# A change to a kernel

A Trainium2 kernel in raw Bass. Each change is traced through the code before it is run; then its result is given, and at the end why.

## The inputs

From the reference program:

~~~python
D_MODEL = 1024
BATCH = 1
SEQ = 256
DEPTH = 2
HEAD_DIM = 64
ATTN_Q_HEADS = 8
ATTN_KV_HEADS = 2
ATTN_GROUP = ATTN_Q_HEADS // ATTN_KV_HEADS
WINDOW = 128
ATTN_BLOCK = 128
ROPE_THETA = 10000.0
ATTN_WIDTH = ATTN_Q_HEADS * HEAD_DIM
KV_WIDTH = ATTN_KV_HEADS * HEAD_DIM
CONV_WIDTH = D_MODEL // 2
SHORT_CONV_K = 3
HY_SPLITS = (ATTN_WIDTH, KV_WIDTH, KV_WIDTH, CONV_WIDTH, CONV_WIDTH, CONV_WIDTH)
HY_IN_WIDTH = sum(HY_SPLITS)
HY_OUT_WIDTH = ATTN_WIDTH + CONV_WIDTH
GLA_HEADS = 4
GLA_KEY_DIM = D_MODEL // 2
GLA_VAL_DIM = D_MODEL
GLA_DK = GLA_KEY_DIM // GLA_HEADS
GLA_DV = GLA_VAL_DIM // GLA_HEADS
GLA_GATE_RANK = 16
GLA_GATE_NORMALIZER = 16.0
GLA_CHUNK = 64
GLA_SPLITS = (GLA_KEY_DIM, GLA_KEY_DIM, GLA_VAL_DIM, GLA_GATE_RANK, GLA_VAL_DIM)
GLA_IN_WIDTH = sum(GLA_SPLITS)
D_FF = 2816
FFN_CONV_K = 3
PLE_DIM = 256
MAX_POS_OFFSET = 1024
N_EVEN = (DEPTH + 1) // 2
N_ODD = DEPTH // 2
RMS_EPS = 1e-6
DEPTH_2 = 1
GRID_W = 64
CTX_LEN = 256
N_HEADS = 8
def setup_inputs(seed=0):
    out = dict(first_inputs(seed))
    for name, value in second_inputs(seed + 1).items():
        if name != "x":
            out[name + "_2"] = value
    return out
def setup_inputs(seed=0):
    import zlib
    import numpy as np
    out = dict(_drawn_inputs(seed))
    spreads = {}
    factors = {'ffn_conv_b': 3.039,
     'ple_norm': 5.294,
     'hy_q_norm': 8.0,
     'hy_k_norm': 8.0,
     'hy_sinks': 6.737,
     'gla_gate_bias': 3.573,
     'gla_o_norm': 3.01,
     'ctx_2': 8.0,
     'c_ctx_2': 4.755,
     'b_mod_2': 5.035,
     'norm1_g_2': 8.0,
     'q_norm_g_2': 8.0,
     'k_norm_g_2': 8.0,
     'conv_dw_b_2': 33.122,
     'conv_ln_g_2': 52.065,
     'conv_ln_b_2': 50.977,
     'norm2_g_2': 8.0,
     'ffn_dw_b_2': 23.77,
     'final_g_2': 9.025}
    for name, (base, spread) in spreads.items():
        noise = np.random.default_rng([zlib.crc32(name.encode()), seed]).standard_normal(out[name].shape)
        drawn = base * np.exp(spread * noise) if base else spread * noise
        out[name] = __import__('jax').numpy.asarray(drawn.astype(out[name].dtype))
    for name, factor in factors.items():
        out[name] = (out[name] * factor).astype(out[name].dtype)
    return out
~~~

## The kernel

This version passes the check below. Parts that the changes do not touch are left out, as marked.

~~~python
from contextlib import ExitStack
import numpy as np
import concourse.bass as bass
from concourse import mybir
from concourse.alu_op_type import AluOpType as ALU
ACT = mybir.ActivationFunctionType
F32 = mybir.dt.float32
F32R = mybir.dt.float32r
I32 = mybir.dt.int32
AX_X = mybir.AxisListType.X
P = 128
S = 256
NT = S // P
D = 1024
KC = D // P
FF = 2816
FC = FF // P
FP = FC // 2
# ... lines 19 to 29 left out
FFN_TILES = 3 * FP
# ... lines 31 to 35 left out
MIX = PLE1 + 5
MIX_AO, MIX_CO, MIX_OUT = MIX + 18, MIX + 22, MIX + 24
FFN2 = MIX + 28
# ... lines 39 to 67 left out
HY_UNITS = {5: (0, 1), 6: (2, 3), 7: (4, 5), 8: (6, 7)}
MIX_UNITS = {MIX + 9: (0, 1), MIX + 11: (2, 3), MIX + 12: (4, 5, 6), MIX + 13: (7, 8), MIX + 14: (9, 10),
# ... lines 70 to 74 left out
        self.count, self.per, self.turn = {}, {}, None
    def take(self, sem, k=1):
        self.count[sem.name] = self.count.get(sem.name, 0) + k
        return self.now(sem)
# ... lines 79 to 83 left out
        self.turn, self.per, self.start = turn, {s.name: k for s, k in per.items()}, dict(self.count)
# ... lines 85 to 89 left out
        self.turn, self.per = None, {}
def program(nc, stream, mod_stream, params_d, consts_d, up_d, x_d, p_d, ctx_d, pos_d, out_d):
    ctx = ExitStack()
    with ctx:
# ... lines 94 to 108 left out
        a_hi = sb("a_hi", [P, KC, S], F32R)
        a_lo = sb("a_lo", [P, KC, S], F32R)
        h_hi = sb("h_hi", [P, 2, S], F32R)
        h_lo = sb("h_lo", [P, 2, S], F32R)
# ... lines 113 to 117 left out
        hidden = sb("hidden", [P, 2, S])
# ... lines 119 to 131 left out
            def take(name, shape, dt=F32):
                t = sb(name, shape, dt, at=at[0])
                at[0] += 4 * int(np.prod(shape[1:]))
                return t
# ... lines 136 to 140 left out
        small = shared("small", [P, 2, 8, 2])
        mixer = at_s[0]
        over, _ = region(ffn_at)
        e_sb = [over(f"e_sb{i}", [P, 2, S]) for i in range(2)]
# ... lines 145 to 180 left out
        on = [over(f"on{i}", [P, 2, S]) for i in range(4)]
# ... lines 182 to 194 left out
        c_hi = mx("c_hi", [P, KC, S], F32R)
        c_lo = mx("c_lo", [P, KC, S], F32R)
# ... lines 197 to 211 left out
        G, U, M0, M1, D0 = 0, 1, 2, 3, 4
# ... lines 213 to 225 left out
        hi_ready = sem("hi_ready")
        lo_ready = sem("lo_ready")
        tile_used = sem("tile_used")
# ... lines 229 to 251 left out
        hhi_ready = sem("hhi_ready")
        h_ready = sem("h_ready")
# ... lines 254 to 268 left out
        att_e = sem("att_e")
        att_p = sem("att_p")
# ... lines 271 to 318 left out
        FFN_TURNS = FP - 2
        block = ctx.enter_context(nc.Block())
        @block.sync
        def _(sp):
            sp.dma_start(x, x_d).then_inc(x_in, 16)
            sp.dma_start(con[:, 0:EARLY_CONSTS], consts_d[:, 0:EARLY_CONSTS]).then_inc(con_in, 16)
            def load(n, turn=None):
                slot = n % SLOTS
                if n >= SLOTS:
                    sp.wait_ge(lo_ready, n - SLOTS + 1 if turn is None else turn * SLOTS + (n - SLOTS + 1))
                src = stream[n] if turn is None else stream[bass.ds(turn * SLOTS + n, 1)].rearrange("a p c -> (a p) c")
                sp.dma_start(landing[slot], src).then_inc(landed[slot], 16)
            def load_mod(m, turn=None):
                if not (turn is None and m == 0):
                    sp.wait_ge(mod_taken, m if turn is None else turn + m)
# ... lines 334 to 336 left out
            def load_ffn(first, m):
                for n in range(first, first + 5):
                    load(n)
                turns = FFN_TURNS
# ... lines 341 to 378 left out
        def _(act):
# ... lines 380 to 383 left out
            def split_hi(n, turn=None):
                if n >= TILES:
                    return
                at = (lambda k, per: k) if turn is None else (lambda k, per: turn * per + k)
                act.wait_ge(landed[n % SLOTS], at(16 * (n // SLOTS + 1), 16))
                if n >= SLOTS:
                    act.wait_ge(tile_used, at(n - SLOTS + 1, SLOTS))
                nc.scalar.activation(w_hi[n % SLOTS], landing[n % SLOTS], ACT.Copy).then_inc(hi_ready, 1)
            def results(n, turn=None):
                act.wait_ge(tile_used, n + 1 if turn is None else turn * SLOTS + (n + 1))
            def freed(n):
                return [(bank_free[b], t.take(bank_free[b])) for b in banks_of(n)]
            def inverse_root(dst, src, scale, sem_):
                act.wait_ge(act_done, own(nc.scalar.activation(dst, src, ACT.Ln, bias=c_("eps"), scale=scale)))
                nc.scalar.activation(dst, dst, ACT.Exp, scale=-0.5).then_inc(sem_, 1)
            def norm_squares(src, ready):
                for j in range(4):
                    if ready:
                        act.wait_ge(*ready[j])
# ... lines 403 to 418 left out
            def out_hi(dst, src, scale=1.0):
                nc.scalar.activation(dst, src, ACT.Copy, scale=scale).then_inc(y_hi_ready, 1)
            def ffn(first, conv, func, both):
                at = PARAMS[conv][0]
                tap = 2 if both else 1
                def base(bank, dst, pair, turn, up):
                    for j in range(2):
                        off = at + 4 * (FC * up + 2 * pair + j)
                        col = lambda k: (par[:, off + k:off + k + 1] if turn is None
                                         else par[:, bass.ds(turn * 8 + (off + k), 1)])
                        nc.scalar.activation(dst[:, j, :], banks[bank][:, j, :], ACT.Identity, bias=col(3),
                                             scale=col(tap)).then_inc(conv_base, 1)
                def gate(pair, n, turn):
                    results(n, turn)
                    base(G, gate_c, pair, turn, 0)
                    t.take(bank_free[G])
                def up(pair, n, turn):
                    results(n, turn)
                    if both:
                        base(U, up_c, pair, turn, 1)
                        t.take(bank_free[U])
                    else:
                        nc.scalar.activation(up_c, banks[U], ACT.Copy).then_inc(bank_free[U], 1)
# ... lines 442 to 472 stand in the diff
                results(first - 1)
                nc.scalar.activation(h_hi, p_sb, ACT.Copy).then_inc(hhi_ready, 1)
                norm(x, ready, a_hi)
                split_hi(first + 2)
                tokens = []
                for c in range(4):
                    n = first + 1 + c
                    split_hi(n + 2)
# ... lines 481 to 501 left out
            def attend_copy(u):
# ... lines 503 to 505 left out
                nc.scalar.activation(pt_sb[u % 2], banks[D0 + 2 + u % 2].rearrange("p a (b c) -> p (a b) c", c=P),
                                     ACT.Copy).then_inc(att_pt, 1)
            def attend_copy_part(u, blocks):
# ... lines 509 to 511 left out
                nc.scalar.activation(pt_sb[u % 2][:, 0:blocks, :],
                                     banks[D0 + 2 + u % 2].rearrange("p a (b c) -> p (a b) c", c=P)[:, 0:blocks, :],
                                     ACT.Copy).then_inc(att_pt, 1)
# ... lines 515 to 526 left out
            def hy_unit(i):
                if i in (6, 10):
                    tt = (i - 6) // 4
                    act.wait_ge(att_o, 4 * (tt + 1))
                    nc.scalar.activation(hy_o[:, :, P * tt:P * tt + P],
                                         banks[M0].rearrange("p a (b c) -> p (a b) c", c=P),
                                         ACT.Copy).then_inc(hy_o_ready, 1)
                if 1 <= i < 9:
                    attend_copy_part(i - 1, 2 * (1 + (i - 1) // 4))
                if i < 8:
                    tt = i // 4
                    w = P * (tt + 1)
                    act.wait_ge(att_m, t.take(att_m))
                    for g in range(2):
                        nc.scalar.activation(e_sb[i % 2][:, g, 0:w], s_sb[i % 2][:, g, 0:w], ACT.Exp,
                                             bias=small[:, i % 2, 1, g:g + 1], scale=HY_SCALE,
                                             accum_out=small[:, i % 2, 2, g:g + 1])
                    nc.scalar.activation(small[:, i % 2, 5, :], small[:, i % 2, 4, :], ACT.Exp).then_inc(att_e, 1)
            def hy_post(n):
                results(n)
                bank = banks[n % 2]
                freed(n)
                if n < HY_KV:
                    head_square(n, bank)
                    nc.scalar.activation(hy_q[:, 2 * n:2 * n + 2, :], bank, ACT.Copy).then_inc(bank_free[n % 2], 1)
                elif n == HY_KV:
                    head_square(2, bank[:, 0:1, :])
                    nc.scalar.activation(hy_k, bank[:, 0, :], ACT.Copy)
                    nc.scalar.activation(hy_v, bank[:, 1, :].rearrange("p (a b) -> p a b", a=NT),
                                         ACT.Copy).then_inc(bank_free[n % 2], 1)
                elif n < HY_CX:
                    j = n - HY_CC
                    nc.scalar.activation(hy_cc[:, 2 * j:2 * j + 2, :], bank, ACT.Copy).then_inc(bank_free[n % 2], 1)
# ... lines 560 to 615 left out
            for n in range(GLA, GLA_OUT):
                split_hi(n + 2)
                if n == GLA + 1:
                    act.wait_ge(glr_ready, 1)
                    nc.scalar.activation(glr, banks[M0][0:16, 0, :], ACT.Copy).then_inc(glr_copied, 1)
# ... lines 621 to 651 left out
            def mix_post(n):
# ... lines 653 to 655 left out
                if j == 0:
                    head_square(0, banks[G])
                    nc.scalar.activation(mk[:, :, S:2 * S], banks[G], ACT.Copy).then_inc(bank_free[G], 1)
                    head_square(1, banks[U])
                    nc.scalar.activation(mk[:, :, 0:S], banks[U], ACT.Copy).then_inc(bank_free[U], 1)
                elif j == 1:
                    nc.scalar.activation(mv[:, 2:4, :], banks[G], ACT.Copy).then_inc(bank_free[G], 1)
                    nc.scalar.activation(mv[:, 0:2, :], banks[U], ACT.Copy).then_inc(bank_free[U], 1)
# ... lines 664 to 666 left out
                elif 6 <= j < 10:
                    head_square(j, banks[b])
                    nc.scalar.activation(mq[:, 2 * j - 12:2 * j - 10, :], banks[b], ACT.Copy).then_inc(bank_free[b], 1)
# ... lines 670 to 674 left out
            def mix_unit(i):
# ... lines 676 to 681 left out
                if i < 16:
                    act.wait_ge(att_m, t.take(att_m))
                    nc.scalar.activation(e_sb[i % 2], banks[D0 + i % 2], ACT.Exp, bias=small[:, i % 2, 1, 0:1],
                                         scale=MIX_SCALE, accum_out=small[:, i % 2, 2, 0:1]).then_inc(att_e, 1)
# ... lines 686 to 689 left out
            for n in range(MIX, MIX_OUT):
# ... lines 691 to 704 left out
                if n == MIX_AO + 1:
                    act.wait_ge(lm_ready, 1)
                    nc.scalar.activation(hrt[:, 0, :], banks[M0][:, 0, :], ACT.Copy, scale=1.0 / 512).then_inc(mu_ready, 1)
                    act.wait_ge(cen_ready, 1)
                    nc.scalar.activation(lsq, acc, ACT.Square).then_inc(lsq_ready, 1)
                if n == MIX_AO + 2:
# ... lines 711 to 717 left out
                    nc.scalar.activation(l_hi, lsq, ACT.Copy).then_inc(lhi_ready, 1)
# ... lines 719 to 731 left out
        def _(dve):
# ... lines 733 to 737 left out
            def chain(ins):
                dve.wait_ge(dve_done, own(ins))
            def split_lo(n, turn=None):
                if n >= TILES:
                    return
                dve.wait_ge(hi_ready, n + 1 if turn is None else turn * SLOTS + (n + 1))
                k = n % SLOTS
                v.tensor_tensor(w_lo[k], landing[k], w_hi[k].bitcast(F32), ALU.subtract).then_inc(lo_ready, 1)
            def results(n, turn=None):
                dve.wait_ge(tile_used, n + 1 if turn is None else turn * SLOTS + (n + 1))
            def freed(n):
                return [(bank_free[b], t.take(bank_free[b])) for b in banks_of(n)]
            def norm(src, gain, hi=None, lo=None, bias=None):
                dve.wait_ge(rt_ready, t.take(rt_ready))
                for k in range(KC + 1):
                    if k < KC:
                        v.scalar_tensor_tensor(nrm[:, k, :], src[:, k, :], gain(k), rstd, ALU.mult,
                                               ALU.mult).then_inc(nf_ready if hi is not None else out_ready, 1)
# ... lines 756 to 764 left out
            def residual(n, j):
                results(n)
                freed(n)
                v.tensor_tensor(x[:, 2 * j:2 * j + 2, :], x[:, 2 * j:2 * j + 2, :], banks[n % 2],
                                ALU.add).then_inc(bank_free[n % 2], 1)
            def out_lo(dst, src, hi):
                dve.wait_ge(y_hi_ready, t.take(y_hi_ready))
                v.tensor_tensor(dst, src, hi.bitcast(F32), ALU.subtract).then_inc(y_ready, 1)
            def ffn(first, conv, both, add):
                at = PARAMS[conv][0]
                def rest(bank, dst, pair, turn, up):
# ... lines 776 to 778 left out
                    for step, (tap, late, early) in enumerate(taps):
                        for j in range(2):
                            off = at + 4 * (FC * up + 2 * pair + j) + tap
                            w = par[:, off:off + 1] if turn is None else par[:, bass.ds(turn * 8 + off, 1)]
                            if step:
                                dve.wait_ge(dve_done, done[j])
                            out = dst[:, j, late:S - early]
                            ins = v.scalar_tensor_tensor(out, banks[bank][:, j, early:S - late], w, out,
                                                         ALU.mult, ALU.add)
                            if step and j:
                                ins.then_inc(bank_free[bank], 1)
                            else:
                                done.append(own(ins))
                def gate(pair, turn):
                    rest(G, gate_c, pair, turn, 0)
                    t.take(bank_free[G])
                def up(pair, turn):
                    if both:
                        rest(U, up_c, pair, turn, 1)
                    t.take(bank_free[U])
# ... lines 799 to 820 stand in the diff
                    pair_steps(2, first + 5, turn)
# ... lines 822 to 829 stand in the diff
            def add_plain(j):
                v.tensor_tensor(x[:, 2 * j:2 * j + 2, :], x[:, 2 * j:2 * j + 2, :], banks[D0 + j],
                                ALU.add).then_inc(res_ready, 1)
                t.take(res_ready)
            def add_gated(j):
                for c in range(2):
                    k = 2 * j + c
                    ins = v.scalar_tensor_tensor(x[:, k, :], banks[D0 + j][:, c, :], mod[:, 40 + k, 0:1],
                                                 x[:, k, :], ALU.mult, ALU.add)
# ... lines 839 to 843 left out
            def ple(first, layer, after=None):
                dve.wait_ge(hhi_ready, t.take(hhi_ready))
                v.tensor_tensor(h_lo, p_sb, h_hi.bitcast(F32),
                                ALU.subtract).then_inc(h_ready, 1)
# ... lines 848 to 857 left out
            def gated(n, c):
# ... lines 859 to 862 left out
                v.tensor_tensor(x[:, 2 * c:2 * c + 2, :], x[:, 2 * c:2 * c + 2, :], sig,
                                ALU.add).then_inc(res_ready, 1)
                t.take(res_ready)
            def head_norm(raw, gain):
                c = raw.shape[1]
                dve.wait_ge(hrt_ready, t.take(hrt_ready))
                v.scalar_tensor_tensor(raw, raw, gain, hrt[:, 0:c, :], ALU.mult, ALU.mult).then_inc(hn_ready, 1)
            def rotate(raw, cos, sin):
# ... lines 871 to 873 left out
                v.tensor_tensor(r, banks[D0][:, 0:c, :], sin.unsqueeze(1).broadcast_to([P, c, S]),
                                ALU.mult).then_inc(hrot_used, 1)
# ... lines 876 to 878 left out
                v.tensor_tensor(raw, raw, r, ALU.add).then_inc(rope_ready, 1)
            dve.wait_ge(x_in, 16)
            dve.wait_ge(par_in, 16)
            norm(x, lambda k: p_("mix_norm0", k), a_hi, a_lo)
            split_lo(0)
            split_lo(1)
            dve.wait_ge(pos_in, 16)
            chain(v.tensor_copy(posf, pos))
            chain(v.tensor_scalar(ang, posf, c_("inv_freq"), None, ALU.mult))
            chain(v.tensor_scalar(turns_of, ang, 1.0 / TWO_PI, ROUND, ALU.mult, ALU.add))
            chain(v.tensor_scalar(turns_of, turns_of, ROUND, None, ALU.subtract))
            for part in TURN_PARTS:
                chain(v.scalar_tensor_tensor(ang, turns_of, -part, ang, ALU.mult, ALU.add))
            v.tensor_scalar(rope_sin, ang, PI_IN, -PI_IN, ALU.min, ALU.max).then_inc(angle_ready, 1)
            chain(v.tensor_scalar(ang, ang, float(np.float32(np.pi / 2)), None, ALU.add))
            chain(v.tensor_scalar(turns_of, ang, PI_IN, -float(np.float32(TWO_PI)), ALU.is_gt, ALU.mult))
            chain(v.tensor_tensor(ang, ang, turns_of, ALU.add))
# ... lines 896 to 904 stand in the diff
                    chain(v.tensor_tensor(sm[:, 6, :], sm[:, 2, :], sm[:, 5, :], ALU.add))
                    chain(v.reciprocal(sm[:, 3, :], sm[:, 6, :]))
                    for g in range(2):
                        e = e_sb[u % 2][:, g, 0:w]
                        ins = v.tensor_scalar(e, e, sm[:, 3, g:g + 1], None, ALU.mult)
                        if g:
# ... lines 911 to 916 stand in the diff
                    s, sm = s_sb[i % 2][:, :, 0:w], small[:, i % 2]
                    dve.wait_ge(att_s, t.take(att_s))
                    v.tensor_tensor(s, banks[D0 + i % 2][:, :, 0:w],
                                    c_("window", 2 * P - w, w).unsqueeze(1).broadcast_to([P, 2, w]),
                                    ALU.add).then_inc(att_masked, 1)
                    dve.wait_ge(att_masked, t.take(att_masked))
                    chain(v.tensor_reduce(sm[:, 0, :], s, AX_X, ALU.max))
                    sinks = p_("sinks", 2 * c, 2)
                    chain(v.scalar_tensor_tensor(sm[:, 0, :], sm[:, 0, :], HY_SCALE, sinks, ALU.mult, ALU.max))
                    chain(v.tensor_scalar(sm[:, 1, :], sm[:, 0, :], -1.0, None, ALU.mult))
                    v.tensor_tensor(sm[:, 4, :], sinks, sm[:, 1, :], ALU.add).then_inc(att_m, 1)
            def hy_post(n):
                f = freed(n)
                b, bank = n % 2, banks[n % 2]
                if HY_CC <= n < HY_CX:
                    cc_tokens.extend(f)
                elif HY_CX <= n < HY_CB:
# ... lines 934 to 937 left out
                    v.tensor_tensor(hy_z[:, pair, :], hy_cc[:, pair, :], bank, ALU.mult).then_inc(bank_free[b], 1)
                    dve.wait_ge(conv_base, t.take(conv_base, 2))
                    for back in (1, 2):
                        for c in (2 * j, 2 * j + 1):
# ... lines 942 to 944 left out
                            own(v.scalar_tensor_tensor(out, hy_z[:, c, 0:S - back], p_("hy_conv", 3 * c + 2 - back),
                                                       out, ALU.mult, ALU.add))
                elif n >= HY_CB:
# ... lines 948 to 951 left out
                    v.tensor_tensor(hy_y[:, pair, :], hy_y[:, pair, :], bank, ALU.mult).then_inc(bank_free[b], 1)
            cc_tokens = []
            for n in range(HY_OUT):
                split_lo(n + 2)
                if n:
                    hy_post(n - 1)
                if 3 <= n <= 5:
                    if n == 3:
                        dve.wait_ge(table_ready, 2)
                    rotate(hy_raw[n - 3], rope_cos, rope_sin)
                if 2 <= n <= 4:
# ... lines 963 to 968 stand in the diff
                k = slice(4 + 2 * j, 6 + 2 * j)
                out_lo(a_lo[:, k, :], hy_y[:, 2 * j:2 * j + 2, :], a_hi[:, k, :])
            for i in (8, 9, 10):
                hy_unit(i)
            for tt in range(NT):
                cols = slice(P * tt, P * tt + P)
                out_lo(a_lo[:, 0:4, cols], hy_o[:, :, cols], a_hi[:, 0:4, cols])
            for n in range(HY_OUT, FFN0):
                if n > HY_OUT:
                    split_lo(n + 2)
# ... lines 979 to 981 left out
            norm(x, lambda k: p_("ffn_norm0", k), a_hi, a_lo)
            ffn(FFN0, "conv0", True, add_plain)
            ple(PLE0, 0)
            norm(x, lambda k: p_("mix_norm1", k), a_hi, a_lo)
            chain(v.memset(ones4, 1.0))
            def distance(level):
# ... lines 988 to 992 left out
                v.tensor_tensor(dl[level % 2].rearrange("p a (b c) -> p (a b) c", c=2 * half), src,
                                src[:, :, half - 1:half].broadcast_to([P, blocks, 2 * half]),
                                ALU.subtract).then_inc(dl_ready, 1)
# ... lines 996 to 1034 left out
            for h in range(4):
# ... lines 1036 to 1041 left out
                v.tensor_tensor(on[h], on[h], gog[:, 2 * h:2 * h + 2, :], ALU.mult).then_inc(on_ready, 1)
# ... lines 1043 to 1050 left out
            norm(x, lambda k: p_("ffn_norm1", k), a_hi, a_lo)
            ffn(FFN1, "conv1", True, add_plain)
            def context_norm():
                dve.wait_ge(mod_done, MOD_TILES)
                chain(v.tensor_tensor(mod, banks[M1].rearrange("p a b -> p (a b)")[:, 0:2 * MOD_OUT]
                                      .rearrange("p (a b) -> p a b", b=2),
                                      p_("b_mod", 0, MOD_OUT).unsqueeze(2).broadcast_to([P, MOD_OUT, 2]), ALU.add))
                for which in range(2):
                    done = own(v.scalar_tensor_tensor(scale1[:, which, :], mod[:, 8:16, which], 1.0, p_("norm1", 0, 8),
                                                      ALU.add, ALU.mult))
                dve.wait_ge(dve_done, done)
                norm(cx, lambda k: scale1[:, 1, k:k + 1], c_hi, c_lo, lambda k: mod[:, k, 1:2])
            ple(PLE1, 1, context_norm)
            norm(x, lambda k: scale1[:, 0, k:k + 1], a_hi, a_lo, lambda k: mod[:, k, 0:1])
            own(v.memset(mh[:, :, 0:pad], 0.0))
# ... lines 1066 to 1081 stand in the diff
                    chain(v.tensor_reduce(sm[:, 0, 0:1], banks[D0 + i % 2].rearrange("p a b -> p (a b)"), AX_X, ALU.max))
                    v.tensor_scalar(sm[:, 1, 0:1], sm[:, 0, 0:1], -MIX_SCALE, None, ALU.mult).then_inc(att_m, 1)
            conv_done = [0] * DVE_CONV
            def conv_taps(a, b):
                for tap in range(a, b):
                    for c in range(DVE_CONV):
                        if tap > 1:
                            dve.wait_ge(dve_done, conv_done[c])
                        ins = v.scalar_tensor_tensor(acc[:, c, :], mh[:, c, tap:tap + S], p_("dw", 31 * c + tap),
                                                     acc[:, c, :], ALU.mult, ALU.add)
# ... lines 1092 to 1095 left out
            def mix_post(n):
                freed(n)
                j, b = n - MIX, n % 2
                if j in (4, 5):
                    pair = slice(2 * j - 8, 2 * j - 6)
                    dve.wait_ge(bank_free[b], t.now(bank_free[b]))
                    v.scalar_tensor_tensor(mh[:, pair, pad:pad + S], (gate_c, up_c)[j % 2], 1.0, ma[:, pair, :],
                                           ALU.add, ALU.mult).then_inc(mh_ready, 1)
                if 18 <= j < 22:
                    results(n)
                    pair = mg[:, 2 * j - 36:2 * j - 34, :]
                    v.scalar_tensor_tensor(pair, pair, 1.0, banks[b], ALU.add, ALU.mult).then_inc(bank_free[b], 1)
                if j >= 22:
                    results(n)
                    for b in (G, U):
                        c = 2 * (j - 22) + b
                        pair = mg[:, KC + 2 * c:KC + 2 * c + 2, :]
                        v.scalar_tensor_tensor(pair, pair, 1.0, banks[b], ALU.add, ALU.mult).then_inc(bank_free[b], 1)
                        dve.wait_ge(bank_free[b], t.now(bank_free[b]))
                        v.tensor_tensor(pair, pair, mg[:, 2 * c:2 * c + 2, :], ALU.add).then_inc(mixed, 1)
            def mix_lo(pair):
                for j in (pair, pair + 1):
                    k = slice(2 * j, 2 * j + 2)
                    dve.wait_ge(y_hi_ready, t.take(y_hi_ready))
                    v.scalar_tensor_tensor(a_lo[:, k, :], mg[:, KC + 2 * j:KC + 2 * j + 2, :], 0.5,
                                           a_hi[:, k, :].bitcast(F32), ALU.mult, ALU.subtract).then_inc(y_ready, 1)
            for n in range(MIX, MIX_OUT):
                split_lo(n + 2)
# ... lines 1124 to 1129 left out
                    head_norm(groups[HEAD_STEPS[j]], gains[HEAD_STEPS[j]])
                for i in MIX_UNITS.get(n, ()):
                    mix_unit(i)
                if n == MIX_AO:
                    mix_unit(18)
                if j == 6:
# ... lines 1136 to 1141 stand in the diff
                if n == MIX_AO + 2:
                    dve.wait_ge(lrt_ready, 1)
                    v.tensor_tensor(acc, acc, hrt[:, 1:2, :].broadcast_to([P, 4, S]), ALU.mult).then_inc(ln_n_ready, 1)
                    dve.wait_ge(lhi_ready, 1)
                    v.tensor_tensor(l_lo, lsq, l_hi.bitcast(F32), ALU.subtract).then_inc(l_ready, 1)
                if n == MIX_CO + 1:
# ... lines 1148 to 1150 left out
            def gated_residual(n, j):
                results(n)
                freed(n)
                for c in range(2):
                    k = 2 * j + c
                    ins = v.scalar_tensor_tensor(x[:, k, :], banks[n % 2][:, c, :], mod[:, 16 + k, 0:1], x[:, k, :],
                                                 ALU.mult, ALU.add)
# ... lines 1158 to 1171 left out
        def _(pool):
            def modulation(m, both, turn=None):
                at = lambda k: k if turn is None else turn + k
                if not (turn is None and m == 0):
                    pool.wait_ge(mod_added, at(m))
                pool.wait_ge(mod_landed, at(m + 1) * 16)
                for which in range(1 + both):
                    scale = silu_c[:, :, which:which + 1].broadcast_to([P, KC, 256])
                    ins = nc.gpsimd.tensor_tensor(mod_mul[which], mod_raw, scale, ALU.mult)
                    ins.then_inc(mod_taken if which == both else pool_half, 1)
                pool.wait_ge(mod_taken, at(m + 1))
                for k in (4, 2, 1):
                    for which in range(1 + both):
                        a = mod_mul[which]
                        dst = a[:, 0:k, :] if k > 1 else mod_sum[:, which:which + 1, :]
                        if k == 1 and which == 0 and not (turn is None and m == 0):
                            pool.wait_ge(mod_done, at(m))
                        ins = nc.gpsimd.tensor_tensor(dst, a[:, 0:k, :], a[:, k:2 * k, :], ALU.add)
                        if which == both:
                            ins.then_inc((mod_four, mod_two, mod_added)[(4, 2, 1).index(k)], 1)
                    if k > 1:
                        pool.wait_ge((mod_four, mod_two)[(4, 2).index(k)], at(m + 1))
# ... lines 1194 to 1199 left out
            for level in range(1, 9):
# ... lines 1201 to 1208 left out
                nc.gpsimd.tensor_tensor(gkp[k], gk, dl[k], ALU.mult).then_inc(qk_ready, 1)
# ... lines 1210 to 1213 left out
            for c in range(DVE_CONV, 4):
                for tap in range(31):
                    tmp = mtmp[tap % 2]
                    dst = tmp if tap else acc[:, c, :]
                    nc.gpsimd.tensor_scalar(dst, mh[:, c, tap:tap + S], p_("dw", 31 * c + tap),
                                            p_("dw_b", c) if tap == 0 else None, ALU.mult,
                                            *([ALU.add] if tap == 0 else [])).then_inc(pool_done, 1)
                    done += 1
                    if tap:
                        pool.wait_ge(pool_done, done)
                        nc.gpsimd.tensor_tensor(acc[:, c, :], acc[:, c, :], tmp, ALU.add).then_inc(pool_done, 1)
# ... lines 1225 to 1228 left out
        def _(pe):
# ... lines 1230 to 1233 left out
            def use(bank, sem_, k=1):
                if bank in reader:
                    pe.wait_ge(*reader[bank])
                reader[bank] = (sem_, t.take(sem_, k))
            def open_tile(n, turn=None):
                pe.wait_ge(lo_ready, n + 1 if turn is None else turn * SLOTS + (n + 1))
# ... lines 1240 to 1248 left out
            def columns(n, src_hi=None, src_lo=None, ready=None, order=range(KC), bank=None, out=2, begin=True,
                        end=True, middle=None):
                src_hi, src_lo = (a_hi, a_lo) if src_hi is None else (src_hi, src_lo)
                b = banks[banks_of(n)[0] if bank is None else bank]
                s = n % SLOTS
                last = len(order) - 1
                steps = [(i, k, j) for i, k in enumerate(order) for j in range(out)]
                if not ready:
                    steps.sort(key=lambda step: step[2])
                for i, k, j in steps:
                    if ready and j == 0:
                        ready(i)
                    if middle and (i, j) == (0, 1):
                        middle()
                    col = slice(256 * k + P * j, 256 * k + P * j + P)
                    ins = three(b[:, j, :], w_hi[s][:, col], w_lo[s][:, col], src_hi[:, k, :], src_lo[:, k, :],
                                begin and i == 0 and (j == 0 or not ready), end and i == last)
                return ins
            def columns_part(n, j, order, begin):
                s = n % SLOTS
                for i, k in enumerate(order):
                    col = slice(256 * k + P * j, 256 * k + P * j + P)
                    ins = three(banks[n % 2][:, j, :], w_hi[s][:, col], w_lo[s][:, col], a_hi[:, k, :], a_lo[:, k, :],
                                begin and i == 0 and j == 0, not begin and i == len(order) - 1)
                return ins
            def tokens_major(n, bank, src_hi, src_lo, col, width, base=0):
                s = n % SLOTS
                flat = banks[bank].rearrange("p a b -> p (a b)")
# ... lines 1277 to 1280 left out
                        cols = slice(P * tt, P * tt + P)
                        mm(out, src_hi[:, k, cols], w_hi[s][:, at], start=(k == 0), stop=False, skip_group_check=True)
                        mm(out, src_hi[:, k, cols], w_lo[s][:, at], start=False, stop=False, skip_group_check=True)
                        ins = mm(out, src_lo[:, k, cols], w_hi[s][:, at], start=False, stop=(k == KC - 1),
                                 skip_group_check=True)
                return ins
# ... lines 1287 to 1299 stand in the diff
                if last and not first:
                    ins.then_inc(d_ready, 1)
                    ins = mm(banks[M0][:, 0, 0:2], c_("ones"), c_("ones", 0, 2), start=True, stop=True)
                ins.then_inc(tile_used, 1)
            def norm_ready(i):
                pe.wait_ge(n_ready, t.take(n_ready))
# ... lines 1306 to 1312 left out
            def modulation(m, turn=None):
                pe.wait_ge(mod_added, m + 1 if turn is None else turn + (m + 1))
                flat = banks[M1].rearrange("p a b -> p (a b)")
                for j in range(2):
                    for which in range(2):
                        col = 4 * m + 2 * j + which
                        out = flat[:, col:col + 1] if turn is None else flat[:, bass.ds(turn * 4 + col, 1)]
                        ins = mm(out, mod_sum[:, which, P * j:P * j + P], c_("one"), start=True, stop=True)
                ins.then_inc(mod_done, 1)
            def ffn(first, m=None):
                def pair_steps(n, begin, turn=None):
                    open_tile(n, turn)
                    columns(n).then_inc(tile_used, 1)
                    open_tile(n + 1, turn)
                    columns(n + 1).then_inc(tile_used, 1)
                    open_tile(n + 2, turn)
                    rows(n + 2, begin, False)
                open_tile(first)
                columns(first, ready=norm_ready).then_inc(tile_used, 1)
                open_tile(first + 1)
                columns(first + 1).then_inc(tile_used, 1)
# ... lines 1334 to 1340 stand in the diff
                    if m is not None:
                        modulation(m, turn)
# ... lines 1343 to 1348 stand in the diff
                norm()
                open_tile(first)
                for j in range(4):
                    use(D0 + j, res_ready)
                rows(first, True, True)
                modulation(m)
                for c in range(4):
                    open_tile(first + 1 + c)
                    columns(first + 1 + c, ready=None if c else norm_ready).then_inc(tile_used, 1)
# ... lines 1358 to 1373 left out
            def hy_unit(i):
                if 1 <= i < 9:
                    u = i - 1
                    blocks = u // 4 + 1
                    pe.wait_ge(att_p, t.take(att_p))
                    use(D0 + 2 + u % 2, att_pt)
                    out = banks[D0 + 2 + u % 2].rearrange("p a (b c) -> p (a b) c", c=P)
                    for g in range(2):
                        for b in range(blocks):
                            ins = nc.tensor.transpose(out[:, g * blocks + b, :], e_sb[u % 2][:, g, P * b:P * b + P],
                                                      c_("eye"))
                    ins.then_inc(att_t, 1)
                if i < 8:
                    if i == 0:
                        pe.wait_ge(rope_ready, t.take(rope_ready, 3))
                    tt, c = i // 4, i % 4
                    w = P * (tt + 1)
                    use(D0 + i % 2, att_masked)
                    for g in range(2):
                        rows_ = slice(64 * g, 64 * g + 64)
                        ins = mm(banks[D0 + i % 2][:, g, 0:w], hy_q[rows_, c, P * tt:P * tt + P], hy_k[rows_, 0:w],
                                 start=True, stop=True)
                        if g == 0:
                            ins.then_inc(att_half, 1)
                            pe.wait_ge(att_half, i + 1)
                    ins.then_inc(att_s, 1)
                if 2 <= i < 10:
                    u = i - 2
                    tt, c, blocks = u // 4, u % 4, u // 4 + 1
                    if u == 0:
                        pe.wait_ge(*token[HY_KV][0])
                    if c == 0:
                        use(M0, hy_o_ready)
                    pe.wait_ge(att_pt, u + 1)
                    out = banks[M0].rearrange("p a (b c) -> p (a b) c", c=P)
                    for g in range(2):
                        for b in range(blocks):
                            ins = mm(out[64 * g:64 * g + 64, c, :], hy_v[:, b, 64 * g:64 * g + 64],
                                     pt_sb[u % 2][:, g * blocks + b, :], start=(b == 0), stop=(b == blocks - 1))
                    ins.then_inc(att_o, 1)
# ... lines 1414 to 1431 left out
            def y_wait(upto):
                def ready(i):
# ... lines 1434 to 1438 left out
            columns(HY_OUT, ready=y_wait([1, 0, 1, 0]), order=conv_k, end=False)
# ... lines 1440 to 1444 left out
            columns(HY_OUT, ready=y_wait([2, 0, 0, 0]), order=att_k, begin=False).then_inc(tile_used, 1)
# ... lines 1446 to 1449 left out
            for n in range(HY_OUT + 2, FFN0):
                open_tile(n)
                columns(n).then_inc(tile_used, 1)
# ... lines 1453 to 1519 left out
            columns(GLA_OUT, ready=y_wait([1, 0, 1, 0, 1, 0, 1, 0])).then_inc(tile_used, 1)
            for n in range(GLA_OUT + 1, FFN1):
                open_tile(n)
                columns(n).then_inc(tile_used, 1)
# ... lines 1524 to 1530 left out
            def mix_unit(i):
                if 1 <= i < 17:
                    u = i - 1
                    pe.wait_ge(att_p, t.take(att_p))
# ... lines 1535 to 1540 left out
                if i < 16:
# ... lines 1542 to 1546 left out
                    use(D0 + i % 2, att_e)
# ... lines 1548 to 1558 left out
                    for b in range(4):
                        ins = mm(banks[M0 + h % 2][:, 0, P * tt:P * tt + P], mv[:, b, P * (h // 4):P * (h // 4) + P],
                                 pt_sb[u % 2][:, b, :], start=(b == 0), stop=(b == 3))
                    ins.then_inc(att_o, 1)
            for n in range(MIX, MIX_OUT):
                j = n - MIX
# ... lines 1565 to 1572 stand in the diff
                elif 18 <= j < 22:
                    ins = columns(n, o_hi, o_lo)
                elif j >= 22:
                    if j == 22:
                        pe.wait_ge(l_ready, 1)
                    s = n % SLOTS
                    for k in range(4):
                        for c in range(4):
                            col = slice(512 * k + P * c, 512 * k + P * c + P)
                            ins = three(banks[(G, U)[c // 2]][:, c % 2, :], w_hi[s][:, col], w_lo[s][:, col],
                                        l_hi[:, k, :], l_lo[:, k, :], k == 0 and c % 2 == 0, k == 3)
                else:
                    units = MIX_UNITS.get(n, ())
                    ins = columns(n, middle=(lambda: mix_unit(units[0])) if units else None)
# ... lines 1587 to 1611 left out
            columns(MIX_OUT, ready=y_wait([1, 0, 1, 0, 1, 0, 1, 0])).then_inc(tile_used, 1)
            for n in range(MIX_OUT + 1, FFN2):
                open_tile(n)
                columns(n).then_inc(tile_used, 1)
# ... lines 1616 to 1639 left out
    half, pair = np.zeros((P, P)), np.zeros((P, P))
# ... lines 1641 to 1660 left out
def kernel(**inputs):
# ... lines 1662 to 1691 left out
    small = {}
# ... lines 1693 to 1734 left out
~~~

## The check

Each version is built for the chip and then run in the instruction-level simulator with its race detector on. The run must end, and the outputs must be finite and agree with the reference within bounds. A version can fail by a data race, a semaphore race, a deadlock, NaN or inf, wrong values, a read of memory that it has not written, or a refusal by the build. The simulator fills memory that was never written with NaN and refuses most reads of bytes that still belong to an earlier tile. The race detector takes semaphore waits and drains, with what follows from them, as order. Queue order serves between TensorE's matmuls and transposes, except in the row-tile case below; on another engine it does not order a compute instruction's write after an earlier compute instruction's read, whatever the distance. It also counts as data races, when nothing orders them, two engines on one PSUM bank and 32-partition quadrant, reads included; two matmuls from different row tiles of one tiling mode into one bank and quadrant; and two Pool instructions in which different Q7 cores both read or both write the same 16 partitions, the cores being counted from each operand's start partition. A wait on an engine's compute instruction covers its earlier compute instructions. Most reads of SBUF or PSUM bytes last written under another tensor's name are refused, padding included.

## Change 1, to the kernel above

~~~diff
--- before.py
+++ after.py
@@ -442,31 +442,33 @@
                         t.take(bank_free[U])
                     act.wait_ge(bank_free[G], t.now(bank_free[G]))
                     nc.scalar.activation(gelu_o, gate_c, func).then_inc(gelu_ready, 1)
-                def hidden_hi(n, turn):
+                def hidden_hi(n, turn, dst=h_hi):
                     act.wait_ge(hidden_ready, t.take(hidden_ready))
                     results(n, turn)
-                    nc.scalar.activation(h_hi, hidden, ACT.Copy).then_inc(hhi_ready, 1)
+                    nc.scalar.activation(dst, hidden, ACT.Copy).then_inc(hhi_ready, 1)
                 def pair_steps(pair, n, turn=None):
                     split_hi(n + 2, turn)
                     hidden_hi(n - 1, turn)
                     split_hi(n + 3, turn)
                     gate(pair, n, turn)
-                    split_hi(n + 4, turn)
+                    if pair < FP - 1:
+                        split_hi(n + 4, turn)
                     up(pair, n + 1, turn)
                 split_hi(first + 2)
                 split_hi(first + 3)
                 gate(0, first, None)
                 up(0, first + 1, None)
                 pair_steps(1, first + 2)
-                turns = FFN_TURNS - (first == FFN2)
+                turns = FFN_TURNS - 1
                 with act.Fori(0, turns, 1) as turn:
                     t.loop(turn, {hidden_ready: 1, bank_free[G]: 1, bank_free[U]: 1})
                     pair_steps(2, first + 5, turn)
                 t.end(turns)
                 for pair in range(2 + turns, FP):
                     pair_steps(pair, first + 3 * pair - 1)
+                hidden_hi(first + FFN_TILES - 3, None, a_hi[:, 0:2, :])
+                split_hi(first + FFN_TILES)
                 split_hi(first + FFN_TILES + 1)
-                hidden_hi(first + FFN_TILES - 2, None)
                 return [(res_ready, t.take(res_ready)) for j in range(4)]
             def ple(first, layer, ready, after=None):
                 act.wait_ge(p_in, 16 * (layer + 1))
@@ -799,22 +801,23 @@
                     dve.wait_ge(bank_free[U], t.now(bank_free[U]))
                     dve.wait_ge(gelu_ready, t.take(gelu_ready))
                     v.tensor_tensor(hidden, gelu_o, up_c, ALU.mult).then_inc(hidden_ready, 1)
-                def hidden_lo():
+                def hidden_lo(dst=h_lo, high=h_hi):
                     dve.wait_ge(hhi_ready, t.take(hhi_ready))
-                    v.tensor_tensor(h_lo, hidden, h_hi.bitcast(F32), ALU.subtract).then_inc(h_ready, 1)
+                    v.tensor_tensor(dst, hidden, high.bitcast(F32), ALU.subtract).then_inc(h_ready, 1)
                 def pair_steps(pair, n, turn=None):
                     split_lo(n + 2, turn)
                     hidden_lo()
                     split_lo(n + 3, turn)
                     gate(pair, turn)
-                    split_lo(n + 4, turn)
+                    if pair < FP - 1:
+                        split_lo(n + 4, turn)
                     up(pair, turn)
                 split_lo(first + 2)
                 split_lo(first + 3)
                 gate(0, None)
                 up(0, None)
                 pair_steps(1, first + 2)
-                turns = FFN_TURNS - (first == FFN2)
+                turns = FFN_TURNS - 1
                 with dve.Fori(0, turns, 1) as turn:
                     t.loop(turn, {dve_done: 6 if both else 3, conv_base: 4 if both else 2, bank_free[G]: 1,
                                   bank_free[U]: 1, gelu_ready: 1, hhi_ready: 1})
@@ -822,8 +825,9 @@
                 t.end(turns)
                 for pair in range(2 + turns, FP):
                     pair_steps(pair, first + 3 * pair - 1)
+                hidden_lo(a_lo[:, 0:2, :], a_hi[:, 0:2, :])
+                split_lo(first + FFN_TILES)
                 split_lo(first + FFN_TILES + 1)
-                hidden_lo()
                 for j in range(4):
                     dve.wait_ge(d_ready, t.take(d_ready))
                     add(j)
@@ -896,9 +900,10 @@
             v.tensor_scalar(rope_cos, ang, PI_IN, -PI_IN, ALU.min, ALU.max).then_inc(angle_ready, 1)
             hy_raw = [hy_q[:, 0:2, :], hy_q[:, 2:4, :], hy_k.unsqueeze(1)]
             hy_gain = [p_("hy_q"), p_("hy_q"), p_("hy_k")]
-            def hy_unit(i):
-                if 1 <= i < 9:
-                    u = i - 1
+            divided = set()
+            def hy_divide(u):
+                if 0 <= u < 8 and u not in divided:
+                    divided.add(u)
                     w = P * (u // 4 + 1)
                     sm = small[:, u % 2]
                     dve.wait_ge(att_e, t.take(att_e))
@@ -911,6 +916,8 @@
                             ins.then_inc(att_p, 1)
                         else:
                             own(ins)
+            def hy_unit(i):
+                hy_divide(i - 1)
                 if i < 8:
                     tt, c = i // 4, i % 4
                     w = P * (tt + 1)
@@ -963,6 +970,8 @@
                     head_norm(hy_raw[n - 2], hy_gain[n - 2])
                 for i in HY_UNITS.get(n, ()):
                     hy_unit(i)
+                if n in HY_UNITS:
+                    hy_divide(HY_UNITS[n][-1])
             split_lo(HY_OUT + 2)
             hy_post(HY_OUT - 1)
             for j in range(2):
@@ -1066,16 +1075,20 @@
             own(v.memset(mh[:, :, pad + S:], 0.0))
             groups = [mk[:, :, S:2 * S], mk[:, :, 0:S]] + [mq[:, 2 * j:2 * j + 2, :] for j in range(4)]
             gains = [p_("k_g"), p_("k_g")] + 4 * [p_("q_g")]
+            divided = set()
+            def mix_divide(u):
+                if 0 <= u < 16 and u not in divided:
+                    divided.add(u)
+                    sm = small[:, u % 2]
+                    dve.wait_ge(att_e, t.take(att_e))
+                    chain(v.reciprocal(sm[:, 3, 0:1], sm[:, 2, 0:1]))
+                    e = e_sb[u % 2]
+                    v.tensor_scalar(e, e, sm[:, 3, 0:1], None, ALU.mult).then_inc(att_p, 1)
             def mix_unit(i):
                 if i >= 4 and i % 2 == 0:
                     h = (i - 4) // 2
                     out_lo(o_lo[:, h, :], banks[M0 + h % 2][:, 0, :], o_hi[:, h, :])
-                if 1 <= i < 17:
-                    sm = small[:, (i - 1) % 2]
-                    dve.wait_ge(att_e, t.take(att_e))
-                    chain(v.reciprocal(sm[:, 3, 0:1], sm[:, 2, 0:1]))
-                    e = e_sb[(i - 1) % 2]
-                    v.tensor_scalar(e, e, sm[:, 3, 0:1], None, ALU.mult).then_inc(att_p, 1)
+                mix_divide(i - 1)
                 if i < 16:
                     sm = small[:, i % 2]
                     dve.wait_ge(att_s, t.take(att_s))
@@ -1136,6 +1149,8 @@
                     dve.wait_ge(conv_base, t.take(conv_base, DVE_CONV))
                 if 6 <= j < 18:
                     conv_taps(1 + 5 * (j - 6) // 2, 1 + 5 * (j - 5) // 2)
+                if n in MIX_UNITS:
+                    mix_divide(MIX_UNITS[n][-1])
                 if n == MIX_AO + 1:
                     dve.wait_ge(mu_ready, 1)
                     v.tensor_tensor(acc, acc, hrt[:, 0:1, :].broadcast_to([P, 4, S]), ALU.subtract).then_inc(cen_ready, 1)
@@ -1287,13 +1302,14 @@
             def rows(n, first, last, turn=None):
                 s = n % SLOTS
                 pe.wait_ge(h_ready, t.take(h_ready))
+                r_hi, r_lo = (a_hi, a_lo) if last and not first else (h_hi, h_lo)
                 order = [(kk, c) for kk in range(2) for c in range(KC)]
                 if last:
                     order.sort(key=lambda step: step[1] // 2)
                 for kk, c in order:
                     col = slice(D * kk + P * c, D * kk + P * c + P)
                     ins = three(banks[D0 + c // 2][:, c % 2, :], w_hi[s][:, col], w_lo[s][:, col],
-                                h_hi[:, kk, :], h_lo[:, kk, :], first and kk == 0 and c % 2 == 0,
+                                r_hi[:, kk, :], r_lo[:, kk, :], first and kk == 0 and c % 2 == 0,
                                 last and kk == 1)
                     if last and not first and kk == 1 and c % 2 and c < KC - 1:
                         ins.then_inc(d_ready, 1)
@@ -1334,7 +1350,7 @@
                 for j in range(4):
                     use(D0 + j, res_ready)
                 pair_steps(first + 2, True)
-                turns = FFN_TURNS - (first == FFN2)
+                turns = FFN_TURNS - 1
                 with pe.Fori(0, turns, 1) as turn:
                     t.loop(turn, {bank_free[G]: 1, bank_free[U]: 1, h_ready: 1})
                     pair_steps(first + 5, False, turn)
@@ -1343,6 +1359,8 @@
                 t.end(turns)
                 for pair in range(2 + turns, FP):
                     pair_steps(first + 3 * pair - 1, False)
+                if m is not None:
+                    modulation(m + turns)
                 open_tile(first + FFN_TILES - 1)
                 rows(first + FFN_TILES - 1, False, True)
             def ple(first, m, after=None):
@@ -1565,8 +1583,8 @@
                 open_tile(n)
                 if j == 0:
                     pe.wait_ge(n_ready, t.take(n_ready, KC))
-                    columns(n, ready=norm_ready, bank=G)
-                    ins = columns(n, c_hi, c_lo, bank=U)
+                    columns(n, c_hi, c_lo, bank=U)
+                    ins = columns(n, ready=norm_ready, bank=G)
                 elif j == 1:
                     tokens_major(n, G, a_hi, a_lo, 0, 256)
                     ins = tokens_major(n, U, c_hi, c_lo, 0, 256)
~~~

### Trace

1. Hunks in order.
   - ACT ffn: `hidden_hi` gains `dst`; the split of n+4 is skipped for pair 10; `turns` becomes `FFN_TURNS - 1` everywhere; the tail writes `a_hi[:, 0:2, :]` under tile first+30, then splits first+33 and first+34.
   - DVE ffn: the same, into `a_lo[:, 0:2, :]`.
   - DVE hy: the division moves into `hy_divide`, also called after each group of `HY_UNITS`. It touches `e_sb`, `small`, att_e, att_p.
   - DVE mix: the same with `mix_divide`, after `conv_taps`.
   - PE `rows`: the last down tile reads `a_hi`/`a_lo`.
   - PE ffn: turns, plus `modulation(m + turns)` after the loop.
   - PE mix j == 0: context columns (bank U) go before the x columns (bank G).

2. Turn counts. FP = 11, so FFN_TURNS = 9 and turns = 8. Pair 1 stands before the loop, turns 0 to 7 are pairs 2 to 9, and `range(2 + turns, FP)` gives pair 10 with n = first+29. In the loop the Python argument is pair 2, so `pair < FP - 1` holds on every trip and n+4 is split. A trip uses 3 tiles and `turn * SLOTS` steps by one trip, so SLOTS is 3. Pair 9 splits first+28, +29, +30; pair 10 splits +31, +32; the tail splits +33, +34. No tile is skipped or doubled, on ACT or DVE, and the next block opens with `split_hi(first + 2)` = +35.

3. Counters. Does `t.loop` fit an unrolled pair 10 with `both` true? Per `rest`, steps 0 and 1 give three `own` and one bank_free: 6 dve_done for both banks, one bank_free each, as the dictionary states. Pair 10 with turn None takes the same tokens by value, as pair 1 does. Column offsets agree: `turn * 8 + off` with pair 2 and turn 8 equals 4·2·10, the direct offset. The sync loop keeps its own count; loads are governed by lo_ready values, which do not depend on who loops.

4. Modulation. The ninth looped call had turn = 8: wait mod_added >= 8 + m + 1, column 32 + 4m + 2j + which. `modulation(m + 8)` waits for m + 9 and writes column 4(m+8) + 2j + which. Both are identical, and the place after rows(first+31) is the old one. Pool's waits on mod_done see the same counts.

5. Is `a_hi` free when ACT overwrites chunks 0 and 1? `results(first + FFN_TILES - 3, None)` waits tile_used >= first+31, and that increment sits on the last matmul of `columns(first + 30)`, the last reader of `a_hi`/`a_lo` in this ffn. Rows of tile first+31 read h_hi/h_lo, untouched by the new write, so dropping the wait on that tile exposes nothing. DVE writes `a_lo` after `dve.wait_ge(hhi_ready, ...)`, which follows ACT's wait, so PE's reads are ordered there too.

6. Does the final row pass read what was written? It waits for h_ready, which DVE raises after `a_lo`, itself after ACT's `a_hi`. `last and not first` is true only for `rows(first + FFN_TILES - 1, False, True)`; the ple call has both true and keeps h_hi. Chunks kk = 0, 1 match slice 0:2, and the F32R dtype and the bitcast of a slice are the forms already used for `a_hi`. DVE may now raise h_ready for pair 10 before PE has met pair 9's wait; the increments come from one engine in order and the wait is a threshold, so each wait's needed increment is settled.

7. Who overwrites `a_hi` next? In ple, ACT executes `results(first - 1)` before `norm(x, ready, a_hi)`. first - 1 is the last down tile, whose tile_used rides on the dummy matmul into M0 behind all rows; the Trainium skill's TensorE page says matmuls complete in program order. The DVE lo write of that norm follows ACT's hi write; the joining line in DVE's `norm` is left out. After FFN2, the printed lines show no later use of `a_hi`.

8. Tail deadlock? PE tile 32 needs lo_ready for tile 32, split in pair 10, and h_ready, raised before `split_lo(first + 33)`. `split_hi(first + 34)` needs tile 31 used, which needs only pair 9's h_ready. The adds follow. No cycle appears.

9. hy_divide order. n = 5: unit 0, then unit 1 with divide 0, then divide 1. n = 6: unit 2 skips divide 1, unit 3 does divide 2, then divide 3. n = 8 ends with divide 7. Units 8 to 10 call with u = 7 (already in `divided`), 8 and 9 (out of range). att_e tokens are taken 0 to 7 in order. `divided` is rebound for mix in the same function, but only after every hy call has run.

10. Can divide 1 stall at n = 5? It needs ACT's exp of unit 1, which needs att_m(1), already raised by DVE unit 1, and ACT's copy of unit 0's transposes. PE's unit 1 issues those transposes before the scores whose att_s DVE has just consumed, and they needed att_p of unit 0, already given. ACT's call site is left out; with the shared `HY_UNITS` table nothing printed makes ACT's unit 1 need a later DVE step.

11. Hazards on `small` and `e_sb`. Divide 2 rewrites row 3 of parity 0, last read by divide 0's scaling. Unit 1's chained waits lie between and cover it. Exp of unit u+2 writes row 2 after att_m(u+2), which DVE issues after divide u. `e_sb[u%2]` is scaled after att_e and read by PE after att_p, as before, only sooner.

12. mix_divide. n = MIX+9 ends with divide 1, MIX+11 with divide 3, MIX+12 (4, 5, 6) with divide 6. The set and the bound u < 16 keep one division per unit, in order. Divide 1 needs ACT's unit 1, which needs PE's unit-0 transposes, placed before the scores DVE has consumed. Row 3 reuse again has `chain(v.tensor_reduce(...))` between. `e_sb` parity is the same as before.

13. Swapped columns. `pe.wait_ge(n_ready, t.take(n_ready, KC))` comes first. On DVE `ple(PLE1, 1, context_norm)` precedes `norm(x, ...)`, so the first eight increments belong to c_hi/c_lo, and the context matmuls are ready exactly then. Then `ready=norm_ready` takes eight more for `a_hi`. Do the start flags survive? Banks U and G are separate zero regions, each with its own begin. `ins` is now G's last matmul, which completes after U's, so ACT's reads of both are covered by tile_used. The bank waits above are in left-out lines common to both orders.

14. Weighing. No fault was found in any hunk. The riskiest access is the write of the hidden high part into `a_hi[:, 0:2, :]`, closed before by `results(first + FFN_TILES - 3, None)` and after by `results(first - 1)` in ple. The residual doubt is a stall from the earlier divisions, through ACT's unprinted call sites. The forecast is a pass.

Verdict before the run: it passes the check (chance of passing: 88 in 100).

### Result

The version passed the check.

## Why change 1 passed

A near version failed with a data race:

~~~text
RaceCondition: Single-core race (core 0)
READ(landing1_50) without proper synchronization with prior op WRITE(landing1_50) that updates landed1 to 272, but this READ only waited on landed1 >= 256. The prior op is SDMA packets on HWDGE queue of SP (qSPDynamicHW) engines 0,1,2,3,4,5,6,7,8,9,10,11,12,13,14,15 (#69 on engine 0).
Prior Instruction I-252 :  SP DMACopy wait:S[lo_ready]>=47 out=[dt.float32@landing1_50_set:[[2048, 128], [1, 2048]]] in=[dt.float32@stream_dram_set+12845056:[[2048, 128], [1, 2048]]] queue=qSPDynamicHW mode=Copy oob_is_err=True cce_op=AluOpType.bypass single_packet=False ant_dge_precooked=True  update:S[landed1]+=16
[cut]
~~~

From that version to this one:

~~~diff
--- before.py
+++ after.py
@@ -460,5 +460,5 @@
                 up(0, first + 1, None)
                 pair_steps(1, first + 2)
-                turns = FFN_TURNS - (first == FFN2)
+                turns = FFN_TURNS - 1
                 with act.Fori(0, turns, 1) as turn:
                     t.loop(turn, {hidden_ready: 1, bank_free[G]: 1, bank_free[U]: 1})
@@ -818,5 +818,5 @@
                 up(0, None)
                 pair_steps(1, first + 2)
-                turns = FFN_TURNS - (first == FFN2)
+                turns = FFN_TURNS - 1
                 with dve.Fori(0, turns, 1) as turn:
                     t.loop(turn, {dve_done: 6 if both else 3, conv_base: 4 if both else 2, bank_free[G]: 1,
@@ -1351,5 +1351,5 @@
                     use(D0 + j, res_ready)
                 pair_steps(first + 2, True)
-                turns = FFN_TURNS - (first == FFN2)
+                turns = FFN_TURNS - 1
                 with pe.Fori(0, turns, 1) as turn:
                     t.loop(turn, {bank_free[G]: 1, bank_free[U]: 1, h_ready: 1})
@@ -1360,4 +1360,6 @@
                 for pair in range(2 + turns, FP):
                     pair_steps(first + 3 * pair - 1, False)
+                if m is not None:
+                    modulation(m + turns)
                 open_tile(first + FFN_TILES - 1)
                 rows(first + FFN_TILES - 1, False, True)
~~~

The easiest place to break was the split guard. Inside `Fori` the call is `pair_steps(2, first + 5, turn)`, so `if pair < FP - 1` tests Python's 2 < 10 and can never skip the split on any trip. `turns = FFN_TURNS - 1` gives 8 trips (pairs 2 to 9). Pair 10 is then unrolled with its real number, the guard skips first+33, and the tail splits it once.

The near version kept `FFN_TURNS - (first == FFN2)`: 9 trips for the first two blocks. Trip 8 already split first+9+24 = first+33, and the tail split it again.

The message fits. I-252 waits lo_ready>=47, so it loads tile 49 (12845056 / 262144 = 49) into slot 1 and brings landed1 to 16·17 = 272. The read waited for 256 = 16·16, which is tile 46's wait. The first split of tile 46 raises `lo_ready` to 47 and releases that load. The second split reads `landing1` with a wait that tile 46's landing already met. The reader is not named; it is likely ACT's repeated `split_hi`. Tile 46 as first+33 puts FFN0 at 13, an inference, since that constant is left out.

The deciding rule, that the refill must be ordered with the read by a wait, comes from the message. The loop argument comes from the code.

On a chip. No chip run of this version is shown, and a pass in the simulator leaves that open.

The trace in hindsight. The forecast was right. Step 2 decided it: its count of 8 trips and "No tile is skipped or doubled" is what the near version broke, although step 14 ranked the `a_hi` write as riskier.

Step 5 is false in "the last reader of `a_hi`/`a_lo` in this ffn": `rows(first + FFN_TILES - 1, False, True)` reads both later, as step 6 says. Tile first+30 is the last reader of the norm's values.

Step 8 is false in "needs only pair 9's h_ready": `open_tile(n + 2, turn)` also waits for `lo_ready` of tile 31.

Step 10 rested on ACT's unprinted call sites, step 12 on PE's partly left-out `mix_unit`, and step 13 on left-out lines of DVE's `norm` and `ple`. The pass settles those doubts for the simulator.

To carry over. When a Python condition guards a step inside a body also traced in a runtime loop, check which Python value the loop passes. Recount by hand which tiles the last trip, the unrolled rest and the tail each split.
